# A change to a kernel

A Trainium2 kernel in Tile. Each change is traced through the code before it is run; then its result is given, and at the end why.

## The inputs

From the reference program:

~~~python
D_MODEL = 1024
BATCH = 1
SEQ = 2048
DEPTH = 1
HEAD_DIM = 64
MIX_WIDTH = D_MODEL
N_MIXERS = 4
HEADS_PER_MIXER = MIX_WIDTH // (N_MIXERS * HEAD_DIM)
GROUP_WIDTH = HEADS_PER_MIXER * HEAD_DIM
N_HEADS_TOTAL = N_MIXERS * HEADS_PER_MIXER
QUERY_BLOCK = 128
NUM_BUCKETS = 32
REL_MAX_DIST = 2048
DILATED_CONFIGS = ((128, 1), (512, 4), (2048, 16))
SWA_WINDOW = 128
SWA_KV_HEADS = HEADS_PER_MIXER // 2
DIFF_QK_DIM = HEAD_DIM // 2
CMP_LEN = 32
CMP_STRIDE = 16
CMP_HIDDEN = 256
SLC_BLOCK = 64
SLC_TOPK = 16
NSA_WINDOW = 512
NSA_BRANCHES = 3
RMS_EPS = 1e-6
NEG_INF = -1e30
FORCE_SELECT = 1e9
TINY = 1e-30
PROJ_SIZES = (
    GROUP_WIDTH, GROUP_WIDTH, GROUP_WIDTH,
    GROUP_WIDTH, SWA_KV_HEADS * HEAD_DIM, SWA_KV_HEADS * HEAD_DIM,
    GROUP_WIDTH, GROUP_WIDTH, GROUP_WIDTH,
    GROUP_WIDTH, HEAD_DIM, HEAD_DIM, HEAD_DIM, HEAD_DIM, HEAD_DIM, HEAD_DIM,
    HEADS_PER_MIXER * NSA_BRANCHES,
    MIX_WIDTH,
)
PROJ_WIDTH = sum(PROJ_SIZES)
def setup_inputs(seed: int = 0) -> dict:
    key = jax.random.key(seed)
    ks = jax.random.split(key, 15)
    nrm = lambda k, shape, sc: sc * jax.random.normal(k, shape, jnp.float32)
    return {
        'x': nrm(ks[0], (BATCH, SEQ, D_MODEL), 1.0),
        'rel_bias_table': nrm(ks[1], (NUM_BUCKETS, N_HEADS_TOTAL), 0.5),
        'norm_w': 1.0 + nrm(ks[2], (DEPTH, D_MODEL), 0.02),
        'w_in': nrm(ks[3], (DEPTH, D_MODEL, PROJ_WIDTH), D_MODEL ** -0.5),
        'w_out': nrm(ks[4], (DEPTH, MIX_WIDTH, D_MODEL), MIX_WIDTH ** -0.5),
        'qk_gain': 1.0 + nrm(ks[5], (DEPTH, 8, HEAD_DIM), 0.02),
        'qk_gain_diff': 1.0 + nrm(ks[6], (DEPTH, 2, DIFF_QK_DIM), 0.02),
        'attn_sinks': nrm(ks[7], (DEPTH, HEADS_PER_MIXER), 1.0),
        'diff_lambda': nrm(ks[8], (DEPTH, 4, DIFF_QK_DIM), 0.1),
        'diff_subln': 1.0 + nrm(ks[9], (DEPTH, HEAD_DIM), 0.02),
        'cmp_pos': nrm(ks[10], (DEPTH, 2, CMP_LEN, HEAD_DIM), 0.02),
        'cmp_w1': nrm(ks[11], (DEPTH, 2, CMP_LEN * HEAD_DIM, CMP_HIDDEN), (CMP_LEN * HEAD_DIM) ** -0.5),
        'cmp_b1': nrm(ks[12], (DEPTH, 2, CMP_HIDDEN), 0.02),
        'cmp_w2': nrm(ks[13], (DEPTH, 2, CMP_HIDDEN, HEAD_DIM), CMP_HIDDEN ** -0.5),
        'cmp_b2': nrm(ks[14], (DEPTH, 2, HEAD_DIM), 0.02),
    }
def setup_inputs(seed=0):
    import zlib
    import numpy as np
    out = dict(_drawn_inputs(seed))
    spreads = {}
    factors = {'norm_w': 5.385,
     'qk_gain': 8.0,
     'qk_gain_diff': 8.0,
     'attn_sinks': 8.0,
     'diff_lambda': 4.771,
     'diff_subln': 8.0,
     'cmp_pos': 8.0,
     'cmp_b1': 8.0,
     'cmp_b2': 8.0}
    for name, (base, spread) in spreads.items():
        noise = np.random.default_rng([zlib.crc32(name.encode()), seed]).standard_normal(out[name].shape)
        drawn = base * np.exp(spread * noise) if base else spread * noise
        out[name] = __import__('jax').numpy.asarray(drawn.astype(out[name].dtype))
    for name, factor in factors.items():
        out[name] = (out[name] * factor).astype(out[name].dtype)
    return out
~~~

## The kernel

This version passes the check below. Parts that the changes do not touch are left out, as marked.

~~~python
import math
from contextlib import ExitStack
import numpy as np
import concourse.bass as bass
import concourse.tile as tile
from concourse import mybir
from concourse._compat import with_exitstack
from concourse.masks import make_identity
F32 = mybir.dt.float32
F32R = mybir.dt.float32r
BF16 = mybir.dt.bfloat16
AF = mybir.ActivationFunctionType
OP = mybir.AluOpType
AX = mybir.AxisListType
S = 2048
D = 1024
NT = S // 128
# ... lines 18 to 47 left out
def _onehot():
# ... lines 49 to 61 left out
    at = 0
    for dist, ok in parts:
        b = _bucket(dist)
        j = np.arange(len(dist)) + at
# ... lines 66 to 68 left out
        at += len(dist)
    return oh
def _consts():
    blk = np.zeros((128, S), np.float32)
    for j in range(32):
        blk[j, j * 64:(j + 1) * 64] = 1.0
    q = np.arange(S)
# ... lines 76 to 80 left out
    sel = np.stack([mul.reshape(NT, 128, 32), add.reshape(NT, 128, 32)], 2)
    sel = np.ascontiguousarray(sel[8:].transpose(1, 0, 2, 3))
    return _onehot(), blk, sel
# ... lines 84 to 87 left out
def tile_hybrid_heads(ctx, tc, a):
    nc = tc.nc
    PE, V, A, G = nc.tensor, nc.vector, nc.scalar, nc.gpsimd
# ... lines 91 to 96 left out
    ps_t = ctx.enter_context(tc.tile_pool(name="ps_t", bufs=3, space=bass.MemoryType.PSUM))
    ps_o = ctx.enter_context(tc.tile_pool(name="ps_o", bufs=1, space=bass.MemoryType.PSUM))
    T = dict(PE=0.0, ACT=0.0, DVE=0.0, POOL=0.0, SP=0.0, DMA=0.0)
    ring = {"s": [0.0] * 2, "pt": [0.0] * 3, "j": [0.0] * 2, "o": [0.0]}
    nxt = dict.fromkeys(ring, 0)
    waiting = []
# ... lines 103 to 108 stand in the diff
        return T[eng] + 120.0
    def mm(n):
        return max(107.0, 0.4167 * n)
    def av(n, ap=0):
        return 0.833 * n + 75.0 + 93.0 * ap
    def vv(n):
        return 1.042 * n + 68.0
    def mv(dst, src, after=0.0):
# ... lines 117 to 120 left out
    class Later:
        def __init__(self, ready, f):
            self.ready, self.f = ready, f
# ... lines 124 to 127 left out
    def defer(ready, f):
        h = Later(ready, f)
        waiting.append(h)
        return h
    def urg():
        return max(urgent[0][0], at("pt"), free("th", 2) if urgent[0][2] else 0.0)
    def soon():
        return min([h.ready for h in waiting if h.f is not None] + [urg() for u in urgent[:1]] + [INF])
    def poll():
        again = True
        while again:
# ... lines 139 to 143 left out
            for h in list(waiting):
                if h.f is None:
                    waiting.remove(h)
                elif h.ready <= T["PE"]:
# ... lines 148 to 150 left out
    def at(tag):
        return ring[tag][nxt[tag]]
    def take(tag):
        while at(tag) == INF:
            force()
        k = nxt[tag]
        nxt[tag] = (k + 1) % len(ring[tag])
        ring[tag][k] = INF
        return tag, k
    def give(slot, t):
        ring[slot[0]][slot[1]] = t
    def force():
        h = min((h for h in waiting if h.f is not None), key=lambda h: h.ready, default=None)
        if urgent and (h is None or urgent[0][0] < h.ready and urg() < INF):
# ... lines 165 to 168 left out
    def free(tag, bufs):
        r = released.setdefault(tag, [])
        return r[len(r) - bufs] if len(r) >= bufs else 0.0
    def alloc(tag, bufs):
        r = released.setdefault(tag, [])
        while free(tag, bufs) == INF:
            force()
        t = free(tag, bufs)
        r.append(INF)
# ... lines 178 to 186 left out
        return all(have(g, p) for p in range(4))
# ... lines 188 to 190 left out
    def step_need(q):
# ... lines 192 to 197 left out
        return INF
    def fill_next(q):
        f = q[0]
        try:
            f[2] = next(f[1])
# ... lines 203 to 206 left out
    def fill_step():
        need = [step_need(q) for q in queues]
        fill_next(next((q for q, n in zip(queues, need) if n <= T["PE"]), queues[need.index(min(need))]))
    def start(name, gen, q=None):
        (fillers if q is None else q).append([name, gen, None])
    def until(cond):
        poll()
        while not cond():
            need = fill_need()
            if need <= T["PE"]:
                fill_step()
            else:
                T["PE"] = max(T["PE"], min(need, soon()))
# ... lines 220 to 228 left out
    def drive(units, nbuf=3, depth=2):
        us, steps = [], []
        tq, pq, cq = [], [], []
        tdone = []
        def new_unit():
            u = units[len(us)]()
            us.append(u)
            tdone.append(0)
            steps.extend(u["s1"])
            for bi in range(len(u["banks"])):
                tq.append((len(us) - 1, bi))
        while len(us) < len(units) or steps or tq or pq or cq:
            poll()
            while not steps and len(us) < len(units) and (
                    len(us) < depth or tdone[len(us) - depth] == len(us[len(us) - depth]["banks"])):
# ... lines 244 to 246 left out
            if cq:
                cand.append((max(cq[0][1], at("pt")), 0))
            if pq and (not cq or pq[0][1] < len(us[pq[0][0]]["banks"]) - 1):
                k, bi = pq[0]
                r = max(us[k]["pready"].get(bi, INF), us[k].get("values", float)())
                cand.append((max(r, at("o")) if bi == 0 else r, 1))
            if tq and len(pq) < nbuf:
                k, bi = tq[0]
                r = us[k]["ready"](bi)
                if r is not None:
                    cand.append((max(r, at("pt")), 2))
            if steps:
                cand.append((steps[0][0](), 3))
            fn = fill_need()
            if fn < INF:
# ... lines 262 to 265 left out
            else:
                c = min(cand) if cand else (INF, 9)
# ... lines 268 to 271 left out
            if c[1] == 0:
                k, r, ot = cq.pop(0)
                us[k]["close"](ot)
            elif c[1] == 1:
                k, bi = pq.pop(0)
                u = us[k]
                prods(u, bi)
                if bi == len(u["banks"]) - 1:
                    u.get("after", lambda: None)()
                    ot = u["pool"].tile([128, u["n"] * 128], F32, name="ot", bufs=1)
                    A.activation(ot, u["po"][:, :u["n"] * 128], AF.Copy)
                    e = op("ACT", av(u["n"] * 128), T["PE"] + 120.0)
                    give(u["slot"], e)
                    cq.append((k, e, ot))
            elif c[1] == 2:
# ... lines 287 to 292 stand in the diff
            else:
                fill_step()
    def turn_bank(u, bi):
        tr, rows, _ = u["banks"][bi]
        slot = take("pt")
        ps = ps_t.tile([128, 512], F32, name="pt")
        for x, src in enumerate(tr):
            PE.transpose(ps[:rows, x * 128:(x + 1) * 128], src(), ident)
# ... lines 301 to 304 left out
        u["split"][bi] = (ph, pl)
        A.activation(ph[:rows, :n], ps[:rows, :n], AF.Copy)
        e = op("ACT", av(n), e)
        def low():
            V.tensor_tensor(pl[:rows, :n], ps[:rows, :n], ph[:rows, :n], op=OP.subtract)
            e2 = op("DVE", vv(n), e)
            give(slot, e2)
            u["pready"][bi] = e2
        defer(e, low)
    def prods(u, bi):
        ph, pl = u["split"].pop(bi)
        _, rows, pr = u["banks"][bi]
        if bi == 0:
            u["slot"] = take("o")
            u["po"] = ps_o.tile([128, 512], F32, name="o")
            u["k"] = 0
        total = 2 * sum(len(b[2]) for b in u["banks"])
        col = 0
        for lhsT, c0, wd in pr:
            for x in (ph, pl):
                u["k"] += 1
                PE.matmul(u["po"][:, c0:c0 + wd], lhsT=lhsT(), rhs=x[:rows, col:col + wd],
# ... lines 327 to 329 left out
    def unit(pool, s1, banks, n, ready, close):
        return dict(pool=pool, s1=s1, banks=banks, n=n, ready=ready, close=close, split={}, pready={})
    def o_turn(ot, n, dst, wt=None):
        slot = take("pt")
        ps = ps_t.tile([128, 512], F32, name="pt")
# ... lines 335 to 364 left out
    TT = {(g, j): dram.tile([256, S], F32, name="t%s%d" % (g, j))
          for g in "CDAB" for j in range(len(GROUPS[g])) if GROUPS[g][j] is not None}
    TC = [dram.tile([128, 16, 128], F32, name="tc%d" % i) for i in range(2)]
    VV = {g: dram.tile([S, VAT[g][1] * 128], F32, name="vv" + g) for g in "CDAB"}
    dg_d = dram.tile([S, 12], F32, name="dg_d")
    gate_d = dram.tile([S, D], F32, name="gate_d")
    y_d = {g: dram.tile([S, 256], F32, name="y" + g) for g in "ABCD"}
    yp_d = dram.tile([S, 256], F32, name="yp_d")
    acc_d = dram.tile([S, D], F32, name="acc_d")
    oc_d = {r: dram.tile([4, S, 66], F32, name="oc%d" % r) for r in (4, 16)}
# ... lines 375 to 400 left out
    def bias_vectors(bp):
# ... lines 402 to 415 left out
        for c0 in range(0, LB, 512):
            n = min(512, LB - c0)
            fs = bp.tile([16, 512], F32, name="fs", bufs=4)
            yield lambda: at("s")
            slot = take("s")
# ... lines 421 to 452 left out
    def split_soon(n, c):
        xt_ready[n, c] = INF
# ... lines 455 to 460 left out
    def weights(g, first=None):
        w = len(COLS[g])
        CH = ((0, 512), (512, w))
        depth = 16 if first else 4
        for hf in range(2):
            for k in range(KT):
                wready[g, hf, k] = INF
        def load(i, after=0.0):
# ... lines 469 to 479 left out
        def split(i, rw, e):
# ... lines 481 to 485 left out
            def low():
# ... lines 487 to 489 left out
                if i + depth < 2 * KT:
                    load(i + depth, wready[g, hf, k])
            defer(e, low)
        return load
    def project(g, first=None):
# ... lines 495 to 502 left out
        after = GORDER[GORDER.index(g) + 1:][:1]
# ... lines 504 to 553 left out
        def values(t, ps, lo, e, then):
            rows = slice(t * 128, (t + 1) * 128)
# ... lines 556 to 561 left out
            def low():
# ... lines 563 to 565 left out
                def go():
                    release(hd, mv(VV[g][rows, :], raw(vs)[:, :nv].rearrange("p h d -> p (h d)")))
# ... lines 568 to 570 left out
        def gates(t, ps, e):
            rows = slice(t * 128, (t + 1) * 128)
# ... lines 573 to 578 left out
            def go():
                if g == "D":
                    mv(dg_d[rows, :], gt[:, 0:12])
                release(hd, mv(gate_d[rows, g0:g1], gt[:, w - e0 - ng:w - e0]))
# ... lines 583 to 585 left out
        def turn(t3, j, gi, keep):
            s4 = slice((t3 - 3) * 128, (t3 + 1) * 128)
            slot = take("pt")
            ps = ps_t.tile([128, 512], F32, name="pt")
# ... lines 590 to 650 left out
        for t in range(NT):
# ... lines 652 to 659 left out
            for ci, (lo, hi) in enumerate(CH):
                n = hi - lo
                ps = None
                for k in range(KT):
                    n_ = n0 + t
                    yield lambda: max(at("j") if ps is None else 0.0, xt_ready.get((n_, k // 4), INF), wready[g, ci, k])
                    if ps is None:
                        slot = take("j")
# ... lines 668 to 674 left out
                    if t == NT - 1:
                        unlock((ci, k))
                    if (t, ci, k) == (NT - 2, 1, 0) and after:
# ... lines 678 to 681 left out
                    if n_ + 1 < NT * len(GORDER):
                        if (ci, k) == (0, 0) and n_:
                            x_load(n_ + 1, 0)
                        if (ci, k) == (0, 2) and n_:
                            x_load(n_ + 1, 1)
                        if (ci, k) == (0, 4):
                            (x_split if n_ else split_soon)(n_ + 1, 0)
                        if (ci, k) == (1, 4):
                            (x_split if n_ else split_soon)(n_ + 1, 1)
                if first and ci == 0:
# ... lines 692 to 697 left out
                if ci == 0:
# ... lines 699 to 711 left out
            if first and t == 2:
                for need in bias_vectors(first):
                    yield need
# ... lines 715 to 717 left out
                e = mv(raw(t_)[half * 64:half * 64 + 64], TT[g, j][i * 128 + r0:i * 128 + r0 + 64, :])
        return e
    def load_q(tq, src, r0, c0, n):
        for i in range(2):
            e = mv(raw(tq)[i * 64:i * 64 + 64], src[i * 128 + r0:i * 128 + r0 + 64, c0:c0 + n])
# ... lines 723 to 738 stand in the diff
            np_ = len(kst) + (mask is not None)
            for i, k in enumerate(kst):
                PE.matmul(ps[:, :n], lhsT=q(), rhs=k[:, k0:k0 + n], start=(i == 0), stop=(i == np_ - 1))
            if mask is not None:
                PE.matmul(ps[:, :n], lhsT=mask[0], rhs=mask[1][:, k0:k0 + n], start=False, stop=True)
            e = op("PE", np_ * mm(n)) + 60.0
            V.tensor_tensor_reduce(st["row"][:, k0:k0 + n], ps[:, :n], rev(H, t * 128 + 127 - k0, n), 1.0, LOW,
                                   OP.add, OP.max, st["mx"][:, ci:ci + 1])
# ... lines 747 to 758 stand in the diff
        blocks = [(b, (0, 1)) for b in range(t + 1)] + [(t + 1, (1,))]
        for i in range(0, len(blocks), 2):
            tr, pr = [], []
            for b, which in blocks[i:i + 2]:
                for j in which:
                    tr.append(lambda j=j, b=b: rows[j][:, b * 128:(b + 1) * 128])
                pr.append((lambda b=b: VS(b), which[0] * 128, 128 * len(which)))
            banks.append((tr, 128, pr))
        return banks
    def group_c():
      with tc.tile_pool(name="cs", bufs=1) as cs, tc.tile_pool(name="cw", bufs=2) as cw:
# ... lines 770 to 775 stand in the diff
        def q_load(h, t0):
            j, r0 = h // 2, (h % 2) * 64
            for m in range(2):
                qq = cw.tile([128, 256], F32R, name="Q%d" % m)
                for c in range(4):
# ... lines 781 to 785 left out
        def k_load(h, k0, n):
            j, r0 = h // 2, (h % 2) * 64
            for m in range(2):
                for c in range(4):
                    e = mv(raw(Km[m])[c * 32:(c + 1) * 32, k0:k0 + n],
                                 TT["C", 2 + j][(c % 2) * 128 + r0 + m * 32:(c % 2) * 128 + r0 + m * 32 + 32,
                                                k0:k0 + n])
            for p in range(k0 // 512, (k0 + n) // 512):
                tm["k", p] = max(tm["k", p], e)
        def h_load(h, c0, n):
            e = hankel(H[:, c0:c0 + n], 8 + h, "full", n, c0)
            for p in range(c0 // 512, (c0 + n) // 512):
                tm["k", p] = e
        def v_load(h, p):
            vs = cs.tile([128, 4, 128], F32R, name="VS", bufs=6)
            e = mv(raw(vs), dv(VV["C"])[:, 4 * p:4 * p + 4, h * 128:(h + 1) * 128])
# ... lines 802 to 810 stand in the diff
                        h_load(h, 0, S)
                    for c0, n in ((0, 512), (512, 1536)) if h else ():
                        def pieces(c0=c0, n=n):
                            h_load(h, c0, n)
                            k_load(h, c0, n)
                        for p in range(c0 // 512, (c0 + n) // 512):
                            tm["k", p] = INF
# ... lines 818 to 822 left out
                if (h, t0 // 4) not in VS:
                    v_load(h, t0 // 4)
                nh, nt = (h, t0 + 2) if t0 < 14 else (h + 1, 0)
                if nh < 4 and have("C", nt // 4):
                    q_load(nh, nt)
# ... lines 828 to 837 stand in the diff
            def mix(i, e):
                nk = (t0 + i + 1) * 128
                ra = cw.tile([128, 2], F32, name="ra")
                V.reciprocal(ra[:, 0:1], den[:, i, 1:2])
                V.scalar_tensor_tensor(ra[:, 1:2], den[:, i, 0:1], nlam, ra[:, 0:1], op0=OP.mult, op1=OP.mult)
                op("DVE", 350.0, e)
                for k0 in range(0, nk, 1024):
                    n = min(1024, nk - k0)
# ... lines 846 to 852 stand in the diff
                return max(max(tm["k", p] for p in range(t0 // 4 + 1)), qready[h, t0])
# ... lines 854 to 861 stand in the diff
                return max(rt[0], rt[1], tm["v"])
            def close(ot):
                O = cw.tile([128, 2, 64], F32, name="O")
                rd = cw.tile([128, 4], F32, name="rd")
                V.reciprocal(rd[:, 0:2], den[:, :, 0])
                e = o_turn(ot, 2, O, rd[:, 0:2])
                sq = cw.tile([128, 64], F32, name="sqo", bufs=1)
                ss = rd[:, 2:4]
                def rest():
# ... lines 871 to 874 left out
                    G.tensor_tensor(ss, ss, expo[:, :2], op=OP.pow)
                    G.tensor_tensor(O, O, ss.unsqueeze(2).broadcast_to([128, 2, 64]), op=OP.mult)
                    G.tensor_tensor(O, O, subln.unsqueeze(1).broadcast_to([128, 2, 64]), op=OP.mult)
                    e3 = op("POOL", 1400.0, e2)
                    last.append(defer(e3 + LATE, lambda: mv(dv(y_d["C"])[:, t0:t0 + 2, h * 64:h * 64 + 64], O)))
# ... lines 880 to 888 stand in the diff
    VC = const.tile([128, 128], F32R, name="VC")
    def compress(cm):
        parts = [cm.tile([128, 512], F32, name="part%d" % i) for i in range(2)]
        hx, h2 = parts[0][:, 0:256], parts[0][:, 256:512]
        hT, kd, sq = parts[0][:, 0:256], parts[0][:, 0:128], parts[0][:, 128:192]
# ... lines 894 to 896 left out
        for ti in range(2):
# ... lines 898 to 918 left out
            yield lambda: at("j")
            slot = take("j")
# ... lines 921 to 947 left out
            def turn_h():
                slot = take("pt")
                ps = ps_t.tile([128, 512], F32, name="pt")
# ... lines 951 to 957 left out
            yield lambda st=st: max(st.get("e", INF), at("j"))
            slot = take("j")
# ... lines 960 to 977 left out
        st = {}
        def turn_k():
            slot = take("pt")
            ps = ps_t.tile([128, 512], F32, name="pt")
# ... lines 982 to 989 left out
        yield lambda: st.get("e", INF)
# ... lines 991 to 994 left out
    def group_d():
      with tc.tile_pool(name="dk", bufs=1) as dk:
# ... lines 997 to 1001 left out
        last = []
        def closing(f):
            while last:
                last.pop(0).run()
            last.append(f)
        HC = [dk.tile([128, 152], F32, name="HC%d" % h) for h in range(4)]
        tm = {}
        def queries(pool):
            Qh, ready = {}, {}
            def load(t):
                for h in range(4):
                    Qh[t, h] = pool.tile([128, 256], F32R, name="DQ%d" % h)
                    ready[t] = load_q(Qh[t, h], TT["D", h // 2], (h % 2) * 64, t * 128, 256)
            load(0)
            return (lambda h, t: Qh[t // 2 * 2, h][:, (t % 2) * 128:(t % 2 + 1) * 128]), ready, load
        def weigh(pool, ot, t, br, den, Y, first):
            o4 = None if first else pool.tile([128, 4, 64], F32, name="o4")
            wt = pool.tile([128, 4], F32, name="wt")
            V.reciprocal(wt, den)
            V.tensor_tensor(wt, wt, sg4[:, t, :, br], op=OP.mult)
            op("DVE", 250.0)
            dst = Y.rearrange("p (h d) -> p h d", d=64)
# ... lines 1024 to 1027 left out
            closing(defer(e + LATE, lambda: mv(yp_d[t * 128:(t + 1) * 128, :], Y)))
        with tc.tile_pool(name="dq", bufs=1) as dq, tc.tile_pool(name="dw", bufs=2) as dw:
            KWH = dq.tile([128, S], F32R, name="KWH")
            KWL = dq.tile([128, S], F32R, name="KWL")
            VW = dq.tile([128, 16, 128], F32R, name="VW")
            HW = [dq.tile([128, 640], F32, name="HW%d" % h) for h in range(4)]
            qt, qready, q_load = queries(dw)
# ... lines 1035 to 1047 left out
            def win_unit(t):
# ... lines 1049 to 1052 left out
                def scores(h, c):
                    if h == 0 and c == 0:
                        if t % 2 == 0 and t + 2 < 16:
                            defer(T["PE"] + LATE, lambda: q_load(t + 2))
                        st["Y"] = dw.tile([128, 256], F32, name="Y")
                        st["mx"] = dw.tile([128, 4, 2], F32, name="mxw")
                        st["nm"] = dw.tile([128, 4], F32, name="nmw")
                        st["den"] = dw.tile([128, 4], F32, name="denw", bufs=4)
                    if c == 0:
                        st[h] = dw.tile([128, 640], F32, name="pw%d" % h)
                    P = st[h]
                    k1 = c * 512
                    m = min(512, n - k1)
                    slot = take("s")
# ... lines 1067 to 1071 left out
                    V.tensor_tensor_reduce(P[:, k1:k1 + m], ps[:, :m], rev(HW[h], (t - b0) * 128 + 127 - k1, m),
                                           1.0, LOW, OP.add, OP.max, st["mx"][:, h, c:c + 1])
                    e = op("DVE", vv(m), e)
                    give(slot, e)
                    if c == nch - 1:
                        nm = st["nm"][:, h:h + 1]
                        V.tensor_reduce(nm, st["mx"][:, h, :nch], AX.X, OP.max, negate=True)
                        e = op("DVE", 130.0, e)
                        def weights():
                            A.activation(P[:, :n], P[:, :n], AF.Exp, bias=nm, accum_out=st["den"][:, h:h + 1])
# ... lines 1082 to 1084 left out
                banks = []
                for b in range(n // 128):
                    banks.append(([(lambda h=h, b=b: st[h][:, b * 128:(b + 1) * 128]) for h in range(4)], 128,
                                  [(lambda b=b: VW[:, b0 + b, :], 0, 512)]))
                s1 = [(lambda: max(at("s"), tm["w"], qready.get(t // 2 * 2, INF)), lambda h=h, c=c: scores(h, c))
                      for h in range(4) for c in range(nch)]
                return unit(dw, s1, banks, 4, lambda bi: st["e"] if st.get("h") == 4 else None,
                            lambda ot: weigh(dw, ot, t, 2, st["den"], st["Y"], True))
            drive([(lambda t=t: win_unit(t)) for t in range(16)])
# ... lines 1094 to 1096 left out
        with tc.tile_pool(name="ds", bufs=1) as ds_:
          selT = ds_.tile([128, 8, 128], BF16, name="selT")
          KSH = ds_.tile([128, S], F32R, name="KSH")
          KSL = ds_.tile([128, S], F32R, name="KSL")
          blk = ds_.tile([128, S], BF16, name="blk")
          VS = ds_.tile([128, 16, 128], F32R, name="VSs")
          H = ds_.tile([128, S], F32, name="Hs")
          with tc.tile_pool(name="dc", bufs=2) as dw:
            qt, qready, q_load = queries(dw)
            load_k(KSH, KSL, "D", 2, 0)
            tm["h"] = tm["l"] = hankel(H, 12, "full", S)
            load_v(VS, "D", 0)
            mv(blk, a["blk"])
            sm = dw.tile([128, 132], F32, name="sm", bufs=1)
            G.memset(sm, 0.0)
            ngs = dw.tile([128, 8, 32], F32, name="ng", bufs=1)
            V.memset(selT, 0.0)
            def cmp_unit(t):
                n = 32 * ((8 * t + 8 + 31) // 32)
                st = {}
# ... lines 1117 to 1132 stand in the diff
                            PE.matmul(ps[:, h * 128:h * 128 + n], lhsT=qt(h, t), rhs=kk[:, :n],
                                      start=(i == 0), stop=(i == 1))
                    e = op("PE", 8 * 107.0) + 60.0
                    for h in range(4):
                        V.tensor_tensor_reduce(P[:, h, :n], ps[:, h * 128:h * 128 + n], rev(HC[h], 31 + 8 * t, n),
                                               1.0, LOW, OP.add, OP.max, mx[:, h:h + 1])
                    e = op("DVE", 4 * vv(n), e)
                    give(slot, e)
                    V.tensor_scalar(mx, mx, -5e29, -1.0, op0=OP.max, op1=OP.mult)
                    e = op("DVE", 130.0, e)
                    def weights():
                        for h in range(4):
                            A.activation(P[:, h, :n], P[:, h, :n], AF.Exp, bias=mx[:, h:h + 1],
                                         accum_out=den[:, h:h + 1])
                        st["e"] = op("ACT", 4 * av(n, 2), e)
                    defer(e, weights)
                def close(ot):
                    V.tensor_scalar(st["den"], st["den"], 1e-30, None, op0=OP.max)
                    weigh(dw, ot, t, 0, st["den"], st["Y"], False)
                    if t >= 8:
                        choose(t, st["P"], st["den"], n, st["sel"])
                bank = ([(lambda h=h: st["P"][:, h, :n]) for h in range(4)], n, [(lambda: VC[:n, :], 0, 512)])
                return unit(dw, [(lambda: max(at("s"), tm["c"], qready.get(t // 2 * 2, INF)), scores)], [bank], 4,
                            lambda bi: st.get("e"), close)
            def choose(t, P, den, n, selc):
                rd = dw.tile([128, 4], F32, name="rdc")
                V.reciprocal(rd, den)
                pn = dw.tile([128, 4, 128], F32, name="pn4", bufs=1)
                for h in range(4):
                    V.tensor_scalar(pn[:, h, :n], P[:, h, :n], rd[:, h:h + 1], None, op0=OP.mult)
# ... lines 1163 to 1167 left out
                im = dw.tile([128, 32], F32, name="im")
                V.tensor_reduce(im, sm[:, 1:129].rearrange("p (j c) -> p j c", c=4), AX.X, OP.add)
                V.tensor_tensor(im, im, sm[:, 0:125:4], op=OP.add)
                V.tensor_tensor(im, im, selc[:, 0, :], op=OP.mult)
                V.tensor_tensor(im, im, selc[:, 1, :], op=OP.add)
                m8 = dw.tile([128, 16], F32, name="m8")
# ... lines 1174 to 1179 left out
                def turn_ng():
                    slot = take("pt")
                    pt = ps_t.tile([128, 512], F32, name="pt")
                    PE.transpose(pt[0:32, 0:128], ng, ident)
                    e2 = op("PE", 107.0) + 60.0
                    V.tensor_copy(selT[0:32, t - 8, :], pt[0:32, 0:128])
                    give(slot, op("DVE", vv(128), e2))
                urgent.append((e + 1000.0, turn_ng, False))
            drive([(lambda t=t: cmp_unit(t)) for t in range(16)], depth=3)
# ... lines 1189 to 1201 stand in the diff
                        tm["l"] = tm["h"] = INF
                        def pieces():
                            tm["l"] = hankel(H[:, 0:512], 12 + h, "full", 512)
                            tm["h"] = hankel(H[:, 512:S], 12 + h, "full", S - 512, 512)
                        defer(T["DVE"], pieces)
                    if t0 % 4 == 0:
                        nh, nt = (h, t0 + 4) if t0 < 12 else (h + 1, 0)
# ... lines 1209 to 1215 stand in the diff
                    return f
                def need():
                    return max(tm["h" if t0 >= 4 else "l"], qready.get((h, t0 // 4 * 4), INF))
# ... lines 1219 to 1225 stand in the diff
                    ts = slice(t0, t0 + 2)
                    O = dx.tile([128, 2, 64], F32, name="Os")
                    yp = dx.tile([128, 2, 64], F32, name="yps")
                    mv(yp, dv(yp_d)[:, ts, h * 64:h * 64 + 64])
                    V.reciprocal(den, den)
                    V.tensor_tensor(den, den, sg4[:, ts, h, 1], op=OP.mult)
                    op("DVE", 250.0)
                    e = o_turn(ot, 2, O, den)
# ... lines 1234 to 1242 stand in the diff
    def group_ab():
      with tc.tile_pool(name="as", bufs=1) as as_, tc.tile_pool(name="aw", bufs=2) as aw:
        QK = [[as_.tile([128, S], F32R, name="A" + x) for x in ("Q", "KH", "KL")],
              [wb[:, 8192 + i * S:8192 + (i + 1) * S] for i in range(3)]]
        Hs, Vs, res, vready = {}, {}, {}, {}
# ... lines 1248 to 1254 left out
        def h_load(h, r):
            H = as_.tile([128, 256], F32, name="AH", bufs=2)
            hankel(H[:, :128 if r == 16 else 256], h, "a%d" % r, 128 if r == 16 else 256)
            Hs[h, r] = H
# ... lines 1259 to 1269 left out
        def v_more():
            while vnext[0] < len(ORDER) and free("AV", 4) < INF:
                v_load(vnext[0])
        def make_a(n):
# ... lines 1274 to 1277 left out
            def setup():
                if h < 3 and 1 <= n % 12 <= 6:
                    qk_load(h + 1, n % 12 - 1)
                if q0 == 0:
                    held.setdefault(h, []).append(alloc("AO", 4))
# ... lines 1283 to 1289 left out
            def scores(half):
                if half == 0:
                    st["P"] = aw.tile([128, 4, 256], F32, name="ap", bufs=3)
                    st["mx"] = aw.tile([128, 4], F32, name="amx", bufs=4)
                P, mx, O, H = st["P"], st["mx"], res[h, r], Hs[h, r]
                Q, KH, KL = QK[h % 2]
                slot = take("s")
                ps = ps_s.tile([128, 512], F32, name="s")
                for j in (2 * half, 2 * half + 1):
# ... lines 1299 to 1301 left out
                    k0 = rho + r * 128 * (i - prevs[j])
                    s0 = (j % 2) * 256
                    for x, kk in enumerate((KH, KL)):
                        PE.matmul(ps[:, s0:s0 + n], lhsT=Q[:, c0:c0 + 127 * r + 1:r],
                                  rhs=kk[:, k0:k0 + (n - 1) * r + 1:r], start=(x == 0), stop=(x == 1))
                        e = op("PE", mm(n)) + 60.0
                for j in (2 * half, 2 * half + 1):
                    n = 128 * (1 + prevs[j])
                    s0 = (j % 2) * 256
                    V.tensor_tensor_reduce(P[:, j, :n], ps[:, s0:s0 + n], rev(H, n - 1, n), 1.0, LOW,
                                           OP.add, OP.max, mx[:, j:j + 1])
# ... lines 1313 to 1315 left out
                V.tensor_scalar(O[:, qs, 64], mx[:, 2 * half:2 * half + 2], -1.0, None, op0=OP.mult)
                e = op("DVE", 130.0, e)
                def weights():
                    for j in (2 * half, 2 * half + 1):
                        n = 128 * (1 + prevs[j])
                        A.activation(P[:, j, :n], P[:, j, :n], AF.Exp, bias=O[:, q0 + j, 64:65],
# ... lines 1322 to 1339 left out
            banks = []
            for pk in packs:
                tr = [(lambda j=j, b=b: st["P"][:, j, b * 128:(b + 1) * 128]) for vb, cc in pk for j, b in cc]
                banks.append((tr, 128, [((lambda vb=vb: Vs[h, r, vb // 4 * 4][0][:, vb % 4, :]), cc[0][0] * 128,
# ... lines 1344 to 1350 left out
            def close(ot):
                O = res[h, r]
# ... lines 1353 to 1370 left out
            def ready(bi):
# ... lines 1372 to 1374 left out
            def room():
                if not have_all("A"):
                    return INF
                return 0.0 if q0 else free("AO", 4)
            need = lambda: max(at("s"), tm[h])
            u = unit(aw, [(room, setup), (need, lambda: scores(0)), (need, lambda: scores(1))], banks, 4, ready, close)
            u["after"] = after
            u["values"] = lambda: vready.get((h, r, q0), INF)
            return u
        pend, held = [], {}
        def join(h, e):
# ... lines 1386 to 1404 left out
            def two(e1):
# ... lines 1406 to 1420 left out
                def go():
                    e3 = mv(dv(y_d["A"])[:, :, h * 64:h * 64 + 64], R[0][:, :, 0:64])
                    for hd in held[h]:
# ... lines 1424 to 1451 left out
        def b_more():
            while len(Bs) < len(BORDER) and free("BK", 3) < INF:
                b_load(*BORDER[len(Bs)])
        blast = []
        def make_b(n):
# ... lines 1457 to 1463 left out
            def scores(i):
                KHb, KLb, Vb, Qb, lo, _ = Bs[g, t0]
                if i == 0:
                    st["P"] = aw.tile([128, 4, 256], F32, name="ap", bufs=3).rearrange("p (i j) c -> p i j c", i=2)
                    for x in ("mx", "nm", "den"):
                        st[x] = aw.tile([128, 4], F32, name="b" + x, bufs=5)
                P, mx, nm, den = st["P"], st["mx"], st["nm"], st["den"]
# ... lines 1471 to 1473 left out
                slot = take("s")
# ... lines 1475 to 1481 left out
                for j in range(2):
                    s0 = j * 256
                    V.tensor_tensor_reduce(P[:, i, j, :n], ps[:, s0:s0 + n], rev(BH[2 * g + j], n - 1, n), 1.0, LOW,
                                           OP.add, OP.max, mx[:, i * 2 + j:i * 2 + j + 1])
# ... lines 1486 to 1488 left out
                V.tensor_tensor(nm[:, c], mx[:, c], sink[:, 2 * g:2 * g + 2], op=OP.max)
                V.tensor_scalar(nm[:, c], nm[:, c], -1.0, None, op0=OP.mult)
                e = op("DVE", 260.0, e)
                def weights():
                    for j in range(2):
                        x = i * 2 + j
                        A.activation(P[:, i, j, :n], P[:, i, j, :n], AF.Exp, bias=nm[:, x:x + 1],
                                     accum_out=den[:, x:x + 1])
                        st[i] = op("ACT", av(n, 2), e)
                defer(e, weights)
            banks = []
            for i in range(2):
                pv = 1 if t0 + i > 0 else 0
                tr = [(lambda i=i, j=j, b=b: st["P"][:, i, j, b * 128:(b + 1) * 128])
                      for b in range(1 + pv) for j in range(2)]
                banks.append((tr, 128, [((lambda i=i, b=b, pv=pv: Bs[g, t0][2][:, t0 + i - pv + b - Bs[g, t0][4], :]),
                                         i * 256, 256) for b in range(1 + pv)]))
            def close(ot):
                O = aw.tile([128, 4, 64], F32, name="BO")
                nm, den = st["nm"], st["den"]
                es = aw.tile([128, 4], F32, name="bes")
                V.tensor_tensor(es.rearrange("p (i j) -> p i j", j=2), nm.rearrange("p (i j) -> p i j", j=2),
# ... lines 1511 to 1514 left out
                V.tensor_tensor(den, den, es, op=OP.add)
                V.reciprocal(den, den)
                op("DVE", 300.0, e)
                e = o_turn(ot, 4, O, den)
                def store():
# ... lines 1520 to 1523 left out
                blast.append(defer(e + LATE, store))
            need = lambda: max(at("s"), bready.get((g, t0), INF))
            u = unit(aw, [(lambda: 0.0, setup), (need, lambda: scores(0)), (need, lambda: scores(1))], banks, 4,
                     lambda bi: st.get(bi), close)
# ... lines 1528 to 1536 left out
        drive([(lambda n=n: make_a(n)) for n in range(len(ORDER))] + [(lambda n=n: make_b(n)) for n in range(len(BORDER))],
              depth=3)
        drain()
    def out_proj(gs, c0, last):
        W, wready = {}, {}
        CH = [(k, c) for c in range(2) for k in range(4)]
        def w_load(i, after=0.0):
# ... lines 1544 to 1546 left out
            wready[CH[i]] = INF
# ... lines 1548 to 1560 left out
        def there(t):
            if not last:
                return T["PE"] if "D" in grouped else INF
            return T["PE"] if "A" in grouped and stored.get(t // 2 * 2, 0) == 2 else INF
        def load(t):
            rows = slice(t * 128, (t + 1) * 128)
            yt = px.tile([128, 512], F32, name="xt")
            for i, g in enumerate(gs):
                mv(yt[:, i * 256:(i + 1) * 256], y_d[g][rows, :])
            gt = px.tile([128, 512], F32, name="raw", bufs=4)
            Z[t] = (yt, gt, mv(gt, gate_d[rows, c0:c0 + 512]))
        def r_load(t):
            rows = slice(t * 128, (t + 1) * 128)
            for c in range(2):
                hk = alloc("stqk", 5)
                R[t, c] = (px.tile([128, 512], F32, name="stqk", bufs=5), hk)
                mv(R[t, c][0], (acc_d if last else a["x"])[rows, c * 512:(c + 1) * 512])
        def gate(t):
# ... lines 1579 to 1583 left out
            Z[t] = (yt, INF)
# ... lines 1585 to 1592 left out
        def turn(t):
            yt, = Z[t]
            slot = take("pt")
            ps = ps_t.tile([128, 512], F32, name="pt")
# ... lines 1597 to 1604 left out
            zready[t] = INF
# ... lines 1606 to 1612 left out
        yield lambda: there(0) if count.get(("gates",), 0) == 64 else INF
        yield lambda: max(wready.get(c, INF) for c in CH)
# ... lines 1615 to 1620 left out
        for t in range(NT):
            for c in range(2):
                ps = None
                for k in range(4):
                    yield lambda: max(zready.get(t, INF), wready.get((k, c), INF), at("j") if ps is None else 0.0)
                    if ps is None:
                        slot = take("j")
# ... lines 1628 to 1638 left out
                    if c == 1 and k == 1 and t + 2 < NT and there(t + 2) < INF:
# ... lines 1640 to 1644 left out
                def go(xr=xr, hk=hk, t=t, c=c):
                    release(hk, mv((a["out"] if last else acc_d)[t * 128:(t + 1) * 128, c * 512:(c + 1) * 512], xr))
# ... lines 1647 to 1650 left out
    with tc.tile_pool(name="first", bufs=1) as fp:
# ... lines 1652 to 1670 left out
def host_arrays(inputs):
    f = lambda n: np.ascontiguousarray(np.asarray(inputs[n]))
    x = f("x")[0]
    onehot, blk, sel = _consts()
# ... lines 1675 to 1681 left out
    arrs = {
# ... lines 1683 to 1698 left out
        "sel": sel,
# ... lines 1700 to 1703 left out
def kernel(**inputs):
# ... lines 1705 to 1711 left out
    aps["out"] = nc.dram_tensor("out_0_dram", (S, D), F32, kind="ExternalOutput").ap()
# ... lines 1713 to 1715 left out
    return r.results[0]["out_0_dram"].reshape(1, S, D)
~~~

## The check

Each version is built for the chip and then run in the instruction-level simulator with its race detector on. The run must end, and the outputs must be finite and agree with the reference within bounds. A version can fail by a data race, a semaphore race, a deadlock, NaN or inf, wrong values, a read of memory that it has not written, or a refusal by the build. The simulator fills memory that was never written with NaN and refuses most reads of bytes that still belong to an earlier tile. Tile gives a tile its slot at its first write; tiles of one tag take their slots in the order in which the code first writes them, while other ready work may be reordered; a deadlock over slots is found when the kernel is built. The race detector takes semaphore waits and drains, with what follows from them, as order. Queue order serves between TensorE's matmuls and transposes, except in the row-tile case below; on another engine it does not order a compute instruction's write after an earlier compute instruction's read, whatever the distance. It also counts as data races, when nothing orders them, two engines on one PSUM bank and 32-partition quadrant, reads included; two matmuls from different row tiles of one tiling mode into one bank and quadrant; and two Pool instructions in which different Q7 cores both read or both write the same 16 partitions, the cores being counted from each operand's start partition. A wait on an engine's compute instruction covers its earlier compute instructions. Most reads of SBUF or PSUM bytes last written under another tensor's name are refused, padding included.

## Change 1, to the kernel above

~~~diff
--- before.py
+++ after.py
@@ -103,6 +103,7 @@
     urgent = []
     fillers = []
     INF = 1e18
+    DEPTH_C, DEPTH_D = 4, 4
     LATE = 3000.0
     def op(eng, ns, after=0.0):
         T[eng] = max(T[eng], after) + ns
@@ -287,6 +288,8 @@
                 k, bi = tq.pop(0)
                 turn_bank(us[k], bi)
                 tdone[k] += 1
+                if tdone[k] == len(us[k]["banks"]) and "turned" in us[k]:
+                    us[k]["turned"]()
                 pq.append((k, bi))
             elif c[1] == 3:
                 steps.pop(0)[1]()
@@ -723,16 +726,33 @@
         return e
     def load_v(dst, g, col):
         return mv(raw(dst), dv(VV[g])[:, :, col * 128:(col + 1) * 128])
-    def row_steps(pool, tag, bufs, q, kst, H, t, need, done, mask=None, free=None):
+    class Rows:
+        def __init__(self, tiles):
+            self.tiles, self.next, self.ready = tiles, 0, [0.0] * (4 * len(tiles))
+        def pick(self, nk):
+            n, i = (nk + 511) // 512, self.next
+            if i % 4 + n > 4:
+                i = (i // 4 + 1) * 4 % len(self.ready)
+            return i, n
+        def need(self, nk):
+            i, n = self.pick(nk)
+            return max(self.ready[i:i + n])
+        def take(self, nk):
+            i, n = self.pick(nk)
+            self.ready[i:i + n] = [INF] * n
+            self.next = (i + n) % len(self.ready)
+            return self.tiles[i // 4][:, i % 4 * 512:i % 4 * 512 + n * 512], (self, i, n)
+    def give_row(h, t):
+        rows, i, n = h
+        rows.ready[i:i + n] = [t] * n
+    def row_steps(pool, store, q, kst, H, t, need, done, mask=None):
         nk = (t + 1) * 128
         st = {}
         steps = []
         def chunk(ci, k0):
             if ci == 0:
-                st["row"] = pool.tile([128, S], F32, name=tag, bufs=bufs)
-                if free:
-                    free[0] = INF
-                st["mx"] = pool.tile([128, 4], F32, name="mx", bufs=5)
+                st["row"], st["h"] = store.take(nk)
+                st["mx"] = pool.tile([128, 4], F32, name="mx", bufs=8)
             n = min(512, nk - k0)
             slot = take("s")
             ps = ps_s.tile([128, 512], F32, name="s")
@@ -747,12 +767,12 @@
             e = op("DVE", vv(n), e)
             give(slot, e)
             if k0 + n == nk:
-                nm = pool.tile([128, 1], F32, name="nm", bufs=5)
+                nm = pool.tile([128, 1], F32, name="nm", bufs=8)
                 V.tensor_reduce(nm, st["mx"][:, :ci + 1], AX.X, OP.max, negate=True)
                 e = op("DVE", 130.0, e)
-                defer(e, lambda: done(st["row"], nm, nk, e))
+                defer(e, lambda: done(st["row"], st["h"], nm, nk, e))
         for ci, k0 in enumerate(range(0, nk, 512)):
-            steps.append((lambda ci=ci: max(at("s"), need(), free[0] if free and ci == 0 else 0.0), lambda ci=ci, k0=k0: chunk(ci, k0)))
+            steps.append((lambda ci=ci: max(at("s"), need(), store.need(nk) if ci == 0 else 0.0), lambda ci=ci, k0=k0: chunk(ci, k0)))
         return steps
     def causal_banks(rows, t, VS):
         banks = []
@@ -770,6 +790,8 @@
         H = cs.tile([128, S], F32, name="H")
         VS = {}
         Km = [cs.tile([128, S], F32R, name="K%d" % m) for m in range(2)]
+        PA = Rows([cs.tile([128, S], F32, name="pa%d" % i) for i in range(4)])
+        PB = Rows([cs.tile([128, S], F32, name="pb")])
         Qc, qready = {}, {}
         tm = {("k", p): 0.0 for p in range(4)}
         tm["v"] = 0.0
@@ -802,9 +824,9 @@
             VS[h, p] = vs
             tm["v"] = e
         def make(h, t0):
-            rows, part = {}, {}
+            rows, part, held = {}, {}, {}
             rt = {}
-            den = cw.tile([128, 2, 2], F32, name="den", bufs=4)
+            den = cw.tile([128, 2, 2], F32, name="den", bufs=6)
             def setup():
                 if t0 == 0:
                     if not h:
@@ -828,10 +850,11 @@
                     if (nh, nt // 4) not in VS:
                         v_load(nh, nt // 4)
             def done(i, m):
-                def f(row, nm, nk, e):
+                def f(row, hr, nm, nk, e):
                     A.activation(row[:, :nk], row[:, :nk], AF.Exp, bias=nm, accum_out=den[:, i, m:m + 1])
                     e = op("ACT", av(nk, 2), e)
                     (rows if m == 0 else part)[i] = row
+                    held[i, m] = hr
                     if m == 1:
                         defer(e, lambda: mix(i, e))
                 return f
@@ -846,7 +869,7 @@
                     V.scalar_tensor_tensor(rows[i][:, k0:k0 + n], part[i][:, k0:k0 + n], ra[:, 1:2],
                                            rows[i][:, k0:k0 + n], op0=OP.mult, op1=OP.add)
                     rt[i] = op("DVE", vv(n))
-                pbfree[0] = rt[i]
+                give_row(held[i, 1], rt[i])
             def q(m, t):
                 return lambda: Qc[h, t0, m][:, (t - t0) * 128:(t - t0 + 1) * 128]
             def need():
@@ -854,8 +877,8 @@
             s1 = [(lambda: 0.0 if have("C", t0 // 4) else INF, setup)]
             for i in range(2):
                 t = t0 + i
-                s1 += row_steps(cw, "pa", 4, q(0, t), [Km[0]], H, t, need, done(i, 0))
-                s1 += row_steps(cw, "pb", 1, q(1, t), [Km[1]], H, t, need, done(i, 1), free=pbfree)
+                s1 += row_steps(cw, PA, q(0, t), [Km[0]], H, t, need, done(i, 0))
+                s1 += row_steps(cw, PB, q(1, t), [Km[1]], H, t, need, done(i, 1))
             def ready(bi):
                 if 0 not in rt or 1 not in rt:
                     return None
@@ -880,9 +903,11 @@
                 while last:
                     last.pop(0).run()
                 last.append(defer(e, rest))
-            return unit(cw, s1, causal_banks(rows, t0, lambda b: VS[h, b // 4][:, b % 4, :]), 2, ready, close)
-        last, pbfree = [], [0.0]
-        drive([(lambda h=h, t0=t0: make(h, t0)) for h in range(4) for t0 in range(0, 16, 2)])
+            u = unit(cw, s1, causal_banks(rows, t0, lambda b: VS[h, b // 4][:, b % 4, :]), 2, ready, close)
+            u["turned"] = lambda: [give_row(held[i, 0], T["PE"] + 60.0) for i in range(2)]
+            return u
+        last = []
+        drive([(lambda h=h, t0=t0: make(h, t0)) for h in range(4) for t0 in range(0, 16, 2)], depth=DEPTH_C)
         drain()
     KCH = const.tile([128, 128], F32R, name="KCH")
     KCL = const.tile([128, 128], F32R, name="KCL")
@@ -1117,16 +1142,16 @@
                 def scores():
                     if t % 2 == 0 and t + 2 < 16:
                         defer(T["PE"] + LATE, lambda: q_load(t + 2))
-                    Y = dw.tile([128, 256], F32, name="Y", bufs=5)
+                    Y = dw.tile([128, 256], F32, name="Y", bufs=8)
                     mv(Y, yp_d[t * 128:(t + 1) * 128, :])
                     if t >= 8:
-                        st["sel"] = dw.tile([128, 2, 32], F32, name="selc", bufs=5)
+                        st["sel"] = dw.tile([128, 2, 32], F32, name="selc", bufs=8)
                         mv(st["sel"], a["sel"][:, t - 8])
                     slot = take("s")
                     ps = ps_s.tile([128, 512], F32, name="s")
-                    P = dw.tile([128, 4, 128], F32, name="pc4", bufs=4)
-                    mx = dw.tile([128, 4], F32, name="mxc", bufs=4)
-                    den = dw.tile([128, 4], F32, name="denc", bufs=4)
+                    P = dw.tile([128, 4, 128], F32, name="pc4", bufs=7)
+                    mx = dw.tile([128, 4], F32, name="mxc", bufs=8)
+                    den = dw.tile([128, 4], F32, name="denc", bufs=8)
                     st.update(P=P, den=den, Y=Y)
                     for h in range(4):
                         for i, kk in enumerate((KCH, KCL)):
@@ -1189,13 +1214,14 @@
             drain()
             closing(Later(0.0, lambda: None))
           with tc.tile_pool(name="dx", bufs=2) as dx:
+            PR = Rows([dx.tile([128, S], F32, name="prow%d" % i, bufs=1) for i in range(4)])
             Qc, qready = {}, {}
             def q_load(h, t0):
                 Qc[h, t0] = dx.tile([128, 512], F32R, name="Qs")
                 qready[h, t0] = load_q(Qc[h, t0], TT["D", h // 2], (h % 2) * 64, t0 * 128, 512)
             q_load(0, 0)
             def make(h, t0):
-                rows, rt = {}, {}
+                rows, rt, held = {}, {}, []
                 den = dx.tile([128, 2], F32, name="dens", bufs=6)
                 def setup():
                     if t0 == 0 and h:
@@ -1209,7 +1235,8 @@
                         if nh < 4:
                             defer(T["PE"] + LATE, lambda: q_load(nh, nt))
                 def done(i):
-                    def f(row, nm, nk, e):
+                    def f(row, hr, nm, nk, e):
+                        held.append(hr)
                         A.activation(row[:, :nk], row[:, :nk], AF.Exp, bias=nm, accum_out=den[:, i:i + 1])
                         rt[i] = op("ACT", av(nk, 2), e)
                         rows[i] = row
@@ -1219,7 +1246,7 @@
                 s1 = [(lambda: 0.0, setup)]
                 for i in range(2):
                     t = t0 + i
-                    s1 += row_steps(dx, "prow", 4,
+                    s1 += row_steps(dx, PR,
                                     lambda t=t: Qc[h, t0 // 4 * 4][:, (t % 4) * 128:(t % 4 + 1) * 128],
                                     [KSH, KSL], H, t, need, done(i), (selT[:, t - 8, :], blk) if t >= 8 else None)
                 def close(ot):
@@ -1234,9 +1261,11 @@
                     G.tensor_tensor(O, O, yp, op=OP.add)
                     e = op("POOL", 420.0, e)
                     closing(defer(e + LATE, lambda: mv(dv(y_d["D"])[:, ts, h * 64:h * 64 + 64], O)))
-                return unit(dx, s1, causal_banks(rows, t0, lambda b: VS[:, b, :]), 2,
-                            lambda bi: max(rt[0], rt[1]) if len(rt) == 2 else None, close)
-            drive([(lambda h=h, t0=t0: make(h, t0)) for h in range(4) for t0 in range(0, 16, 2)])
+                u = unit(dx, s1, causal_banks(rows, t0, lambda b: VS[:, b, :]), 2,
+                         lambda bi: max(rt[0], rt[1]) if len(rt) == 2 else None, close)
+                u["turned"] = lambda: [give_row(hr, T["PE"] + 60.0) for hr in held]
+                return u
+            drive([(lambda h=h, t0=t0: make(h, t0)) for h in range(4) for t0 in range(0, 16, 2)], depth=DEPTH_D)
             drain()
     stored = {}
     grouped = set()
~~~

### Trace

1. The hunks, in order.
- Adds `DEPTH_C, DEPTH_D = 4, 4`.
- `drive` calls `turned` after a unit's last `turn_bank`.
- New `Rows` and `give_row`: a host-side ring of 512-column pieces over fixed tiles. `row_steps` takes its row from it, and `mx` goes from 5 to 8 bufs.
- `nm` goes from 5 to 8 bufs, `done` receives the handle, and the step's need uses `store.need`.
- `group_c`: tiles `pa0..pa3` and `pb` move from `cw` to `cs`; `den` goes from 4 to 6 bufs; `held` is added; `pbfree` is replaced; depth is 4.
- `cmp_unit`: `Y` and `selc` go from 5 to 8 bufs, `pc4` from 4 to 7, `mxc` and `denc` from 4 to 8.
- `dx`: `prow0..3` with bufs=1, `held`, `turned`, depth 4.

2. Does `pick` stay in bounds? PA has 16 pieces. At t0=0, nk=128 and 256 give n=1, pieces 0 and 1. Units t0=0,2 use pieces 0-3. Units t0=4,6 have n=2 and use (4,5), (6,7), (8,9), (10,11). At t=8, n=3 and i=12, so pieces 12-14 and next=15. At t=9, 3+3>4 moves i to 16%16=0. From there each row fills one tile, and t=12..15 have n=4. The slice ends at `i%4*512+n*512` ≤ 2048 columns and nk ≤ n·512. PB has 4 pieces, and an overflow gives (0+1)·4%4=0. All slices lie inside their tiles.

3. Is a piece reused in trace order? PA is returned in `turned`, after the last `PE.transpose` reading `rows[j]` is traced. PB is returned at the end of `mix`, after the last read of `part[i]`. PR is returned in `turned`, and `held` has both handles because `ready` demands `len(rt) == 2`. `need` is INF until the return. Most of the lines that handle an INF candidate (262-265 and 268-271) are left out. With INF respected, each overwrite is traced after the reads of the same named tile, and the dependency tracking orders them. `causal_banks` reads blocks b ≤ t0 from row 0 and b ≤ t0+1 from row 1, all written by that row's `tensor_tensor_reduce`.

4. Can the host ring stall? Rows are taken in unit order. A unit needs at most two PA tiles, and the older unit's rows are complete before the newer one takes any. PB waits only on a deferred `mix`. The oldest unit can always proceed, so the ring makes progress.

5. Space. In `group_c`, pa and pb total 5×8 KiB both before and after, and `mx`, `nm` and `den` add under 1 KiB. `dx` keeps 4×8 KiB. In `dc`, `Y` adds 3×1 KiB, `selc` 3×256 B and `pc4` 3×2 KiB, with small extras, about 10 KiB per partition. `dc` then holds roughly DQ 8, Y 8, pc4 14, selc 2, ph/pl, ot 2, pn4 2 and o4 2 KiB, around 50 KiB. The later `dx` beside the same `ds` holds prow 32, Qs 4, ot and split tiles, about 50 KiB. The pool total cannot be formed from the printed lines, and the 207 KiB-scale limit is a possible but unproven concern.

6. Do shared tags survive four units in flight? Unit k is created when unit k-4 is fully turned, and only when `steps` is empty, so every score matmul of unit k-1 is already traced.
- `Q%d` in C has 2 bufs. The setup of unit k loads Q for k+1 into the slot of k-1, whose readers are all traced.
- `Qs` has 2 bufs. The load for (h,t0+4) is deferred from setup at t0%4==0 and replaces (h,t0-4), whose scores are traced by then.
- `den` has 6 bufs. Unit k's first write needs unit k-6 closed. In flight are 4 unturned units, up to 3 entries in `pq`, and `cq`. The condition `not cq or pq[0][1] < last` keeps `cq` at 1 entry. At t0=0 there are 2 blocks, giving 1 bank, and at t0=2 there are 4 blocks, giving 2 banks. Units are created up to k with k-4 turned; k-5 and k-6 may still sit in `pq` or `cq`. The exp of unit k writing `den` before `close` of k-6 is traced could form a cycle. It needs k-6 unclosed while k-5 and k-4 are turned. With nbuf=3, `pq` holds 3 banks, so k-6 in `cq`, then k-5 and k-4 in `pq`, fits only around the one-bank and two-bank units. `close` has first priority at a small ready time, so this is possible but improbable.

7. `VS` in C, 6 bufs, is another tight tag. Each head has 4 tiles, and tile j takes the slot of j-6. (h+1,0) is loaded in the setup of (h,14) and replaces (h-1,2), long finished. (h+1,1) is loaded in the setup of (h+1,2) and replaces (h-1,3). (h+1,2) is loaded in the setup of (h+1,6) and replaces (h,0), last read by `prods` of (h,14), bank 0. Unit (h+1,6) is k, and (h,14) is k-4. At creation k-4 is fully turned: its 9 banks passed through `pq`, capped at 3, so banks 0-5 are produced. VS(h,0) covers blocks 0-3, banks 0-1, which are done. (h+1,3) is loaded at (h+1,10) and replaces (h,1), finished by k-6. The readers precede the load in the trace, so depth 4 just fits.

8. `H` and `Km` are reloaded in the setup at t0==0 of the next head. Their readers are score steps only, all traced before that unit is created. The reload is deferred, with `tm` set to INF until it is issued. The same holds for `Hs` in D. Depth has no effect on this order.

9. `mx` and `nm` have 8 bufs. `mx` is read by the reduce in the row's own last chunk. `nm` is read by the deferred exp. In C, PB limits lead to 4 m=1 rows, so at most about 9 rows could be pending only if `poll` never ran their exps. The exps fire once `T["PE"]` passes `e`, and the two "s" slots tie PE time to DVE time, leaving about 2-3 pending.

10. The `O`, `rd`, `Os` and `yps` tags are bounded by `last` and `closing`, which run one close at a time regardless of depth. The `cmp_unit` drive keeps depth=3 and only gains slots. No engine instruction is added or removed, and no operand changes dtype or memory.

11. Weighing. No printed line gives a certain fault. The possible ones, in order of meeting: SBUF exhaustion from the roughly 10 KiB added in `dc` (build refusal), then a slot cycle on `den` at depth 4. The riskiest new access is the overwrite of a PA piece, closed by `give_row(held[i, 0], ...)` in `turned` after the last transpose. The forecast is a pass.

Verdict before the run: it passes the check (chance of passing: 66 in 100).

### Result

The version passed the check.

## Why change 1 passed

A near version deadlocked:

~~~text
DeadlockException: Deadlock detected!
Tile Y_14075 (needed by I-14076, InstDMACopy from kernel.py::118) is waiting for a slot of tag 'Y' (without tag= or offset=, a tile's tag is its name) of pool 'dc' (bufs=5); all of that tag's slots are held by Y_13707, Y_13728, Y_13864, Y_13891, Y_14054.
Tile pc4_14080 (needed by I-14091, InstCustomDveAnt from kernel.py::1162) is waiting for a slot of tag 'pc4' (without tag= or offset=, a tile's tag is its name) of pool 'dc' (bufs=4); all of that tag's slots are held by pc4_13733, pc4_13869, pc4_13896, pc4_14059.
[cut]
~~~

From that version to this one:

~~~diff
--- before.py
+++ after.py
@@ -1143,14 +1143,14 @@
                     if t % 2 == 0 and t + 2 < 16:
                         defer(T["PE"] + LATE, lambda: q_load(t + 2))
-                    Y = dw.tile([128, 256], F32, name="Y", bufs=5)
+                    Y = dw.tile([128, 256], F32, name="Y", bufs=8)
                     mv(Y, yp_d[t * 128:(t + 1) * 128, :])
                     if t >= 8:
-                        st["sel"] = dw.tile([128, 2, 32], F32, name="selc", bufs=5)
+                        st["sel"] = dw.tile([128, 2, 32], F32, name="selc", bufs=8)
                         mv(st["sel"], a["sel"][:, t - 8])
                     slot = take("s")
                     ps = ps_s.tile([128, 512], F32, name="s")
-                    P = dw.tile([128, 4, 128], F32, name="pc4", bufs=4)
-                    mx = dw.tile([128, 4], F32, name="mxc", bufs=4)
-                    den = dw.tile([128, 4], F32, name="denc", bufs=4)
+                    P = dw.tile([128, 4, 128], F32, name="pc4", bufs=7)
+                    mx = dw.tile([128, 4], F32, name="mxc", bufs=8)
+                    den = dw.tile([128, 4], F32, name="denc", bufs=8)
                     st.update(P=P, den=den, Y=Y)
                     for h in range(4):
~~~

The tight spot is `cmp_unit`, whose `Y` and `pc4` slots no host ring guards. The deciding rule comes from the code of `drive`. With `depth=3`, unit k starts once k-3 is turned, `pq` holds three one-bank units, and `cq` holds one. So k-6 may still be unclosed, and seven units are alive.

For `t >= 8`, `choose` reads `P` inside `close`, so `pc4` can need 7 slots. The store of `Y` is deferred through `closing` until as late as the next close, so `Y` can need 8. The lines `name="pc4", bufs=7` and `name="Y", bufs=8` meet those counts.

In the near version, `pc4_14080` waits on four holders (bufs=4) and `Y_14075` on five (bufs=5). The releasing `close` work was likely traced behind them; the message is cut before the cycle. Tile found it while building, so no program existed.

The earlier passing kernel had the same small counts, and no printed line bounded them there. Its clock `T` likely ordered the closes early enough, and the new depths shifted that order.

`den` at `bufs=6` is one below the same worst count in `group_c`. The pass shows that it held in this build's order. The chip was not run.

The trace in hindsight. The trace missed the nearest risk. Step 10 dismissed `cmp_unit` as "only gains slots" without counting live units, though the near version deadlocks without that growth; step 11 ranked the growth only as a space risk. Steps 2 to 4 and 7 closed the ring and `VS` risks; step 6 closed `Q%d` and `Qs` and left `den` open.

Step 7 is false at "its 9 banks": unit (h,14) has 16 blocks, so 8 banks, with banks 0-4 produced. It is also false at "last read by `prods` of (h,14), bank 0": VS(h,0) covers blocks 0-3, so bank 1 reads it last. Its conclusion stands.

Step 3 rested on left-out lines, step 5 on an unformed total, and step 9's "about 2-3 pending" on a guess. The result settles that SBUF fits and that `den` forms no cycle in this build.

To carry over. When a change shifts a host-side scheduler's depth or clock, recount the worst number of live units for every tag without a host ring, from first write to the last traced read or deferred store, in the stages whose depth is unchanged too. Treat a raised `bufs` as a sign of such a count and compare the two.
